# A change to a kernel

A Trainium2 kernel in raw Bass. Each change is traced through the code before it is run; then its result is given, and at the end why.

## The inputs

From the reference program:

~~~python
D_MODEL = 1024
BATCH = 1
SEQ = 256
DEPTH = 2
CTX_LEN = 256
GRID_W = 64
RET_HEADS = 4
RET_DK = 128
RET_DV = 128
RET_W = RET_HEADS * RET_DV
RET_CHUNK = 128
NA_HEADS = 8
NA_DH = 64
NA_W = NA_HEADS * NA_DH
NA_WIN_ROWS = 8
NA_WIN_COLS = 16
NA_ROW_BLOCK = 8
GQA_HEADS = 8
GQA_KV_HEADS = 2
GQA_DH = 64
GQA_W = GQA_HEADS * GQA_DH
GQA_KV_W = GQA_KV_HEADS * GQA_DH
Q_BLOCK = 128
ROPE_THETA = 10000.0
EPS = 1e-6
N_BRANCH = 3
IN_SPLITS = (RET_W, RET_W, RET_W, RET_W, NA_W, NA_W, NA_W, NA_W, GQA_W, GQA_KV_W, GQA_KV_W, GQA_W, N_BRANCH * D_MODEL)
IN_COLS = 4 * RET_W + 4 * NA_W + 2 * GQA_W + 2 * GQA_KV_W + N_BRANCH * D_MODEL
N_MIXERS = 2
N_A = (DEPTH + 1) // 2
N_B = DEPTH // 2
D_FF = 2816
LRU_WIDTH = D_MODEL
LRU_HEADS = 16
LRU_HEAD_DIM = LRU_WIDTH // LRU_HEADS
LRU_C = 8.0
CONV_WIDTH = 4
SG_WIDTH = D_MODEL
SG_HEADS = 8
SG_HEAD_DIM = SG_WIDTH // SG_HEADS
CHUNK = 128
NORM_EPS = 1e-6
_drawn_inputs = setup_inputs
def setup_inputs(seed=0):
    out = dict(first_inputs(seed))
    for name, value in second_inputs(seed + 1).items():
        if name != "x":
            out[name + "_2"] = value
    return out
def setup_inputs(seed=0):
    import zlib
    import numpy as np
    out = dict(_drawn_inputs(seed))
    spreads = {}
    factors = {'norm_w': 2.894,
     'ret_gn_w': 5.487,
     'na_rpb': 8.0,
     'q_norm_w': 8.0,
     'k_norm_w': 8.0,
     'rec_gate_a_b_2': 60.81,
     'rec_gate_x_b_2': 32.919,
     'sg_v_norm_2': 3.601}
    for name, (base, spread) in spreads.items():
        noise = np.random.default_rng([zlib.crc32(name.encode()), seed]).standard_normal(out[name].shape)
        drawn = base * np.exp(spread * noise) if base else spread * noise
        out[name] = jnp.asarray(drawn.astype(out[name].dtype))
    for name, factor in factors.items():
        out[name] = (out[name] * factor).astype(out[name].dtype)
    return out
~~~

## The kernel

This version passes the check below. Parts that the changes do not touch are left out, as marked.

~~~python
from contextlib import ExitStack
import numpy as np
import concourse.bass as bass
from concourse import mybir
F32 = mybir.dt.float32
F32R = mybir.dt.float32r
ALU = mybir.AluOpType
ACT = mybir.ActivationFunctionType
AX_X = mybir.AxisListType.X
P = 128
D = 1024
KC = D // P
SEQ = 256
BOTH = 2 * SEQ
DEPTH = 2
GRID_W = 64
# ... lines 17 to 20 left out
DH = 64
RPB_COLS = 31
D_FF = 2816
FC = D_FF // P
EPS = 1e-6
RAW = 6
SPLIT = 3
# ... lines 28 to 35 left out
    for layer in range(DEPTH):
        ada = [("ada", 0, n) for n in range(16, 24)] + [("ada", 1, n) for n in range(24)] if layer == 0 else []
# ... lines 38 to 55 left out
    for layer in range(DEPTH):
# ... lines 57 to 79 left out
        cols = slice(P * n, P * n + P)
        if kind == "ada":
            out[t] = column_tile(a["ada_w"][layer], cols)
        elif kind in ("gq", "gg"):
            out[t] = column_tile(a["w_in"][layer], IN_AT[kind] + GQA_COLS[n])
        elif kind in IN_AT:
# ... lines 86 to 88 left out
        elif kind in ("w_na_o", "w_ret_o"):
# ... lines 90 to 92 left out
        elif kind in ("ffn_g", "ffn_u"):
# ... lines 94 to 157 left out
def lay_out_bias(rpb):
    pad = np.pad(rpb, ((0, 0), (0, 0), (0, 0), (GRID_W - 16, GRID_W - 16)))
    shifted = np.stack([pad[..., GRID_W - 1 - q:2 * GRID_W - 1 - q] for q in range(GRID_W)], axis=3)
    by_row = np.stack([shifted[:, :, 5 - r:11 - r] for r in range(2)], axis=2)
# ... lines 162 to 174 stand in the diff
        self.dc, self.evac, self.f, self.first_half = dc, evac, f, first_half
        self.g, self.gate, self.h, self.half_n = g, gate, h, half_n
        self.hp, self.j, self.job, self.k = hp, j, job, k
        self.key_at, self.keys, self.layer, self.live = key_at, keys, layer, live
        self.m, self.m_n, self.mixer, self.norm = m, m_n, mixer, norm
        self.o_use, self.outs, self.part, self.s_use = o_use, outs, part, s_use
        self.slot, self.sq, self.src, self.t = slot, sq, src, t
        self.t_use, self.t_uses, self.tile, self.turn = t_use, t_uses, tile, turn
        self.u, self.up, self.what = u, up, what
class Schedule:
    def __init__(self):
        self.steps = []
        self.counts = {}
        self.uses = {}
        self.tile = 0
        self.half = 0
        self.background = []
        self.due = []
        self.bn = 0
    def count(self, kind):
        n = self.counts.get(kind, 0)
        self.counts[kind] = n + 1
        return n
    def use(self, bank):
        n = self.uses.get(bank, 0)
        self.uses[bank] = n + 1
        return n
    def add(self, kind, **fields):
        step = Step(kind=kind, n=self.count(kind), **fields)
        self.steps.append(step)
        return step
# ... lines 206 to 222 left out
    def product(self, what, src, n, blocks=KC, parts=(3, 3, 2), **fields):
        kind = TILES[self.tile][0]
        assert kind == what, (kind, what, self.tile)
        first_half = blocks < KC and self.half == 0
        job = Step(kind="job", n=self.use("G"), tile=self.tile, src=src, cols=n, blocks=blocks, what=what,
                   first_half=first_half, half_n=self.count("half") if first_half else None, **fields)
        base = 0 if blocks == KC else 4 * self.half
        if base == 0:
            self.split_ahead(self.tile)
        at = 0
# ... lines 233 to 242 left out
def schedule_layer(s, layer, h_norm):
    live = BOTH if layer == 0 else SEQ
    blocks = live // P
    groups = []
    first = {"h": h_norm}
    def src():
        return dict(src="h", norm=first.pop("h", None))
    def proj(what, n):
        return s.product(what, n=n, **src())
# ... lines 252 to 254 left out
        job = proj(name, BOTH)
# ... lines 256 to 263 left out
    def gate(name, g):
        job = proj(name, live)
        g.gate = s.add("gate", job=job, g=g, cols=live)
# ... lines 267 to 272 left out
        units = []
# ... lines 274 to 281 left out
        g.units = units
# ... lines 283 to 316 left out
        g.bias = s.add("bias", g=g)
# ... lines 318 to 323 left out
    ada = list(range(16, 24)) + [24 + n for n in range(24)] if layer == 0 else []
# ... lines 325 to 345 left out
        for dc in (2 * q, 2 * q + 1):
# ... lines 347 to 350 left out
        for i, dc in enumerate((2 * q, 2 * q + 1)):
# ... lines 352 to 363 left out
        job = proj(name, n)
# ... lines 365 to 392 left out
    norm = new_norm(s, live if layer == 0 else SEQ)
# ... lines 394 to 461 stand in the diff
    for n in range(KC):
        job = s.product("rec_y", n=SEQ, src="h", norm=None)
        s.add("rec_y", job=job, c=n)
        s.add("rec_decay", c=n)
    for n in range(KC):
        s.add("rec_root", c=n)
# ... lines 468 to 503 stand in the diff
    return (0 if i == 0 else 3 * i - 1) + (which == "u")
def block_kernel(nc, weights, params, consts, tokens, rpb, gate_a, gate_x, spatial, spatial_b, out):
# ... lines 506 to 508 left out
    with ctx:
        def sb(name, shape, dt=F32, stack=None):
            return (stack or ctx).enter_context(nc.sbuf_tensor(name, shape, dt))
        def sem(name):
            return ctx.enter_context(nc.semaphore(name))
# ... lines 514 to 517 left out
        h_hi = sb("h_hi", [P, KC, BOTH], F32R)
        h_lo = sb("h_lo", [P, KC, BOTH], F32R)
# ... lines 520 to 523 left out
        ada = sb("ada", [P, DEPTH, 24, 2])
        ada_a = sb("ada_a", [P, KC, 2])
        eps = sb("eps", [P, 1])
# ... lines 527 to 531 left out
        square = sb("square", [P, 2, BOTH])
        rstd = sb("rstd", [P, BOTH])
        scaled = sb("scaled", [P, 2, BOTH])
# ... lines 535 to 537 left out
        def C_(name):
            at = CONST_AT[name]
            return con[:, at:at + dict(CONSTS)[name]]
# ... lines 541 to 547 left out
        bias = hb("bias", [P, 2, 2, 6 * GRID_W])
# ... lines 549 to 574 left out
        mean_var = hb("mean_var", [P, 4, 2])
# ... lines 576 to 581 stand in the diff
        hid_lo = sb("hid_lo", [P, 2, SEQ], F32R)
# ... lines 583 to 585 left out
        rows_out = sb("rows_out", [P, 2, D])
        mixer = ExitStack()
        r_pad = sb("r_pad", [P, KC, SEQ + 3], stack=mixer)
# ... lines 589 to 591 left out
        y_act = sb("y_act", [P, KC, SEQ], stack=mixer)
# ... lines 593 to 595 left out
        sg_v = sb("sg_v", [P, KC, SEQ], stack=mixer)
        sg_u = sb("sg_u", [P, KC, SEQ], stack=mixer)
# ... lines 598 to 602 left out
        bank = [ctx.enter_context(nc.psum_tensor(f"bank{i}", [P, 512], F32)) for i in range(8)]
        G, S, T, O, M = bank[0:2], bank[2:4], bank[4:6], bank[6], bank[7]
# ... lines 605 to 607 left out
        tile_used = sem("tile_used")
        half_used = sem("half_used")
        g_free = [sem("g_free0"), sem("g_free1")]
        s_full, s_free = sem("s_full"), [sem("s_free0"), sem("s_free1")]
        t_full, t_free = sem("t_full"), [sem("t_free0"), sem("t_free1")]
        o_full, o_free = sem("o_full"), sem("o_free")
# ... lines 614 to 620 stand in the diff
        bias_landed, bias_ready = [sem("bias_landed0"), sem("bias_landed1")], sem("bias_ready")
        biased, max_ready, sum_ready = sem("biased"), sem("max_ready"), sem("sum_ready")
# ... lines 623 to 627 left out
        o_hi_ready, o_lo_ready = sem("o_hi_ready"), sem("o_lo_ready")
        head_rstd, qk_normed, cos_ready, rot_done = sem("head_rstd"), sem("qk_normed"), sem("cos_ready"), sem("rot_done")
# ... lines 630 to 635 stand in the diff
        ffn_added = sem("ffn_added")
        mix_zero, mix_landed = sem("mix_zero"), sem("mix_landed")
# ... lines 638 to 641 left out
        v_ready, v_normed, ws_cut = sem("v_ready"), sem("v_normed"), sem("ws_cut")
        mix_step = sem("mix_step")
        rows_stored = sem("rows_stored")
        def evacuated(job):
            return g_free[job.n % 2], job.n // 2 + 1
        def complete(job):
            return (half_used, job.half_n + 1) if job.first_half else (tile_used, job.tile + 1)
# ... lines 649 to 652 left out
        def residual_ready(up, k):
            if up.kind == "turn_in":
                return t_out(up.t_use)
            if up.kind in ("gated_residual", "plain_residual"):
# ... lines 657 to 663 stand in the diff
            if g.branch in ("gqa", "gqa_kv"):
# ... lines 665 to 668 left out
        def norm_weight(norm, k):
            name, row = norm.layer
            at = PARAM_AT[name] + KC * row + k
            return par[:, at:at + 1]
        def key_blocks(u):
            return range(u.key_at // P, u.key_at // P + u.keys // P)
        Q_SCALE = {"na": DH ** -0.5, "ret": 1.0}
        K_SCALE = {"na": 1.0, "ret": float(np.float32(P) ** np.float32(-0.5))}
        DECAY = 3 * P
        ffn_bank = [M, T[0], T[1], O]
        y_jobs = [st.job for st in steps if st.kind == "rec_y"]
        u_jobs = [st.job for st in steps if st.kind == "sg_u"]
# ... lines 681 to 702 left out
        def _(pool):
# ... lines 704 to 737 left out
            def merge_step(st):
# ... lines 739 to 742 left out
                pool.tensor_tensor(v, v, branch_sum[:, st.dc % 2, 0:st.cols], ALU.add).then_inc(added, 1)
            def spatial_weights_step(st):
# ... lines 745 to 751 stand in the diff
                if st.n == 0:
# ... lines 753 to 767 left out
            def rec_root_step(st):
                pool.wait_ge(root_out, st.n + 1)
# ... lines 770 to 776 stand in the diff
                if st.kind == "scores" and st.u.bias:
# ... lines 778 to 781 left out
        def _(act):
# ... lines 783 to 807 left out
            def turn_in_step(st):
                if st.k % 2:
                    return
                act.wait_ge(t_full, st.t_use + 1)
# ... lines 812 to 838 stand in the diff
                g, n = st.g, st.job.cols
                act.wait_ge(*complete(st.job))
                dst = g_buf(g, "q" if st.what == "query" else "k")
                scale = (Q_SCALE if st.what == "query" else K_SCALE)[g.branch]
# ... lines 843 to 906 left out
            def head_norm_step(st):
                n = st.cols
                act.wait_ge(m_full, st.m + 1)
                nc.scalar.activation(head_sq[:, 0:n], M[:, 0:n], ACT.Sqrt, bias=eps[:, 0:1]).then_inc(m_free, 1)
# ... lines 911 to 922 stand in the diff
                    nc.scalar.activation(hid_hi[:, i % 2, :], hidden[:, i % 2, :], ACT.Copy).then_inc(hid_hi_ready, 1)
                def round_(i, r=None):
# ... lines 925 to 928 left out
                    silu(i + 1, r)
# ... lines 930 to 935 stand in the diff
                peeled = 2 if t0 + 3 * FC == NT else 0
# ... lines 937 to 944 left out
            def rec_gates_step(st):
# ... lines 946 to 948 left out
                nc.scalar.activation(g_a[:, st.c, :], b[:, 0:SEQ], ACT.Sigmoid, bias=par[:, at_a:at_a + 1])\
# ... lines 950 to 963 stand in the diff
                scale = lam[:, 0, st.c:st.c + 1]
                nc.scalar.activation(th[:, st.c, :], g_a[:, st.c, :], ACT.Tanh, scale=scale).then_inc(decays, 1)
# ... lines 966 to 974 left out
            def mix_split(c, n):
# ... lines 976 to 992 stand in the diff
                    .then_inc(t_free[st.t_use % 2], 1)
            def sg_mix_step(st):
                mix_split(st.c, KC + st.n)
            run = {"split": split_step, "turn_in": turn_in_step, "square": square_step, "rms": rms_step,
                   "normed": normed_step, "evacuate": evacuate_step, "value_rows": value_rows_step,
# ... lines 998 to 1004 stand in the diff
                if st.kind in run:
                    run[st.kind](st)
        @block.vector
        def _(dve):
# ... lines 1009 to 1046 left out
            def ada_scale_step(st):
                at = PARAM_AT["norm_w"] + KC * st.layer
                dve.wait_ge(*evacuated(last_ada[st.layer]))
                for j in range(2):
# ... lines 1051 to 1059 stand in the diff
                    dve.wait_ge(rstd_ready, norm.n + 1)
                if st.h is not None and k >= 2:
                    dve.wait_ge(h_lo_ready, st.h - 1)
                if norm.how == "ada":
                    if k == 0:
                        dve.wait_ge(a_ready, 2 * norm.layer + 2)
                    for j in range(2):
                        at = slice(SEQ * j, SEQ * j + SEQ)
                        ins = dve.scalar_tensor_tensor(out=scaled[:, k % 2, at], in0=x[:, k, at],
# ... lines 1069 to 1092 stand in the diff
                if k == KC - 1:
                    h_low(st, c)
# ... lines 1095 to 1207 left out
            def rotate_step(st):
# ... lines 1209 to 1218 left out
                dve.wait_ge(cos_ready, st.n + 1)
                dve.wait_ge(m_free, st.m + 1)
# ... lines 1221 to 1229 stand in the diff
                    dve.tensor_tensor(hidden[:, i % 2, :], silu_g[:, i % 2, :], S[i % 2][:, 0:SEQ], ALU.mult)\
                        .then_inc(hid_ready, 1)
# ... lines 1232 to 1236 left out
                def round_(i, r=None):
                    a = t0 + 2 + 3 * i
# ... lines 1239 to 1249 stand in the diff
                with dve.Fori(0, (FC - 2 - peeled) // 2) as r:
                    round_(1, r)
                    round_(2, r)
                for i in range(FC - 1 - peeled, FC - 1):
                    round_(i)
# ... lines 1255 to 1268 stand in the diff
                w = [par[:, at + KC * i:at + KC * i + 1] for i in range(4)]
# ... lines 1270 to 1275 stand in the diff
                dve.tensor_scalar(dst, r_pad[:, c, 0:SEQ], w[0], par[:, b:b + 1], ALU.mult, ALU.add)\
                    .then_inc(conv_step, 1)
# ... lines 1278 to 1318 left out
            def sg_mix_step(st):
# ... lines 1320 to 1325 left out
                q = mix_t[:, c % 2, :].rearrange("p (t d) -> p t d", t=2)
                s = S[st.s_use % 2][:, 0:SEQ].rearrange("p (t d) -> p t d", t=2)
# ... lines 1328 to 1340 stand in the diff
                   "conv": conv_step_dve, "rec_decay": rec_decay_step, "rec_scan": rec_scan_step,
# ... lines 1342 to 1346 left out
        def _(pe):
# ... lines 1348 to 1397 left out
            def turn_in_step(st):
                pe.wait_ge(con_landed, 16)
                pe.wait_ge(tok_landed, 32)
                if st.t_use >= 2:
                    pe.wait_ge(t_free[st.t_use % 2], st.t_use // 2)
# ... lines 1403 to 1417 stand in the diff
                pe.wait_ge(f_ready, st.f + 1)
                pe.wait_ge(t_free[st.t_use % 2], st.t_use // 2)
# ... lines 1420 to 1504 left out
            def ffn_step(st):
                f, t0, norm = st.n, st.t, st.norm
                def up(i, which, r=None, first=False):
# ... lines 1508 to 1515 stand in the diff
                            pe.wait_ge(h_lo_ready, norm.chunks[k].h + 1)
                        ins = three(dst, (t % SPLIT, k), h_hi[:, k, 0:SEQ], h_lo[:, k, 0:SEQ], k == 0, k == KC - 1)
# ... lines 1518 to 1530 left out
                def round_(i, r=None):
                    up(i + 1, "g", r)
# ... lines 1533 to 1538 stand in the diff
                    round_(1, r)
                    round_(2, r)
                down(FC - 1, last=True)
            def rec_gates_step(st):
# ... lines 1543 to 1548 left out
                nc.tensor.matmul(s[:, SEQ:BOTH], gate_w[:, 1, st.c, :], r_conv[:, st.c, :], start=True, stop=True)\
# ... lines 1550 to 1555 stand in the diff
                    for h in range(4):
                        ins = nc.tensor.transpose(T[u % 2][:, P * h:P * h + P], ws[:, 4 * i + h, :], ident)
# ... lines 1558 to 1565 left out
            def sg_mix_step(st):
                pe.wait_ge(*t_out(st.turn.t_use))
                pe.wait_ge(s_free[st.s_use % 2], st.s_use // 2)
                for b in range(2):
# ... lines 1570 to 1576 stand in the diff
                   "rotate": rotate_step, "ffn": ffn_step, "rec_gates": rec_gates_step,
# ... lines 1578 to 1581 left out
def kernel(**inputs):
# ... lines 1583 to 1598 left out
    args = [nc.dram_tensor(f"in_{n}", v.shape, F32, kind="ExternalInput").ap() for n, v in arrays.items()]
    args.append(nc.dram_tensor("out", (SEQ, D), F32, kind="ExternalOutput").ap())
# ... lines 1601 to 1603 left out
~~~

## The check

Each version is built for the chip and then run in the instruction-level simulator with its race detector on. The run must end, and the outputs must be finite and agree with the reference within bounds. A version can fail by a data race, a semaphore race, a deadlock, NaN or inf, wrong values, a read of memory that it has not written, or a refusal by the build. The simulator fills memory that was never written with NaN and refuses most reads of bytes that still belong to an earlier tile. The race detector takes semaphore waits and drains, with what follows from them, as order. Queue order serves between TensorE's matmuls and transposes, except in the row-tile case below; on another engine it does not order a compute instruction's write after an earlier compute instruction's read, whatever the distance. It also counts as data races, when nothing orders them, two engines on one PSUM bank and 32-partition quadrant, reads included; two matmuls from different row tiles of one tiling mode into one bank and quadrant; and two Pool instructions in which different Q7 cores both read or both write the same 16 partitions, the cores being counted from each operand's start partition. A wait on an engine's compute instruction covers its earlier compute instructions. Most reads of SBUF or PSUM bytes last written under another tensor's name are refused, padding included.

## Change 1, to the kernel above

~~~diff
--- before.py
+++ after.py
@@ -162,13 +162,14 @@
     by_row = by_row.reshape(DEPTH, NA_HEADS // 2, 2, 2, 6, GRID_W, GRID_W)
     return by_row.transpose(0, 1, 3, 5, 2, 4, 6).reshape(DEPTH, NA_HEADS // 2, P, 2, 6 * GRID_W)
 class Step:
-    def __init__(self, kind, n, add_n=None, at=None, b=None, base=None, before=None, bias=None, blocks=None,
+    def __init__(self, kind, n, chunks=None, first=None, last=None, units=None, how=None, up_n=None, add_n=None, at=None, b=None, base=None, before=None, bias=None, blocks=None,
                  bn_at=None, br=None, branch=None, c=None, cols=None, dc=None, evac=None, f=None,
                  first_half=None, g=None, gate=None, h=None, half_n=None, hp=None, j=None, job=None, k=None,
                  key_at=None, keys=None, layer=None, live=None, m=None, m_n=None, mixer=None, norm=None,
                  o_use=None, outs=None, part=None, s_use=None, slot=None, sq=None, src=None, t=None,
                  t_use=None, t_uses=None, tile=None, turn=None, u=None, up=None, what=None):
         self.kind, self.n = kind, n
+        self.chunks, self.first, self.last, self.units, self.how, self.up_n = chunks, first, last, units, how, up_n
         self.add_n, self.at, self.b, self.base = add_n, at, b, base
         self.before, self.bias, self.blocks, self.bn_at = before, bias, blocks, bn_at
         self.br, self.branch, self.c, self.cols = br, branch, c, cols
@@ -394,68 +395,77 @@
     for dc in range(KC):
         job = s.product("w_out", n=live, src="m", norm=None)
         up = s.add("gated_residual", job=job, dc=dc, layer=layer, cols=live)
-        s.add("square", norm=norm, k=dc, up=up, sq=s.count("sq"))
-        if dc >= 1:
-            s.add("square_sum", norm=norm, k=dc - 1)
-    s.add("square_sum", norm=norm, k=KC - 1)
+        square(s, norm, dc, 1, up)
     if layer == 0:
         norm.cols = BOTH
     return norm
-def new_norm(s, cols):
-    norm = Step(kind="norm", n=s.count("norm"), cols=cols, m=s.use("M"))
-    return norm
-def finish_norm(s, norm, how, layer=None):
-    norm.how, norm.layer = how, layer
-    s.add("rms", norm=norm)
-    split = how in ("ada", "h")
-    norm.chunks = [s.add("normed", norm=norm, k=k, f=s.count("f") if split or how == "out" else None,
-                         h=s.count("h") if split else None, t_use=s.use("T") if how == "out" else None)
-                   for k in range(KC)]
-    return norm
-def squares(s, norm, ups):
-    for k in range(KC):
-        s.add("square", norm=norm, k=k, up=ups[k], sq=s.count("sq"))
-        if k >= 1:
-            s.add("square_sum", norm=norm, k=k - 1)
-    s.add("square_sum", norm=norm, k=KC - 1)
+def new_norm(s, cols, how=None, weight=None):
+    return Step("norm", s.count("norm"), cols=cols, m=s.use("M"), how=how, layer=weight, units=[], chunks=[])
+def square(s, norm, k, chunks, up):
+    st = s.add("square", norm=norm, k=k, blocks=chunks, up=up, first=not norm.units,
+               add_n=s.count("sq_add") if norm.units else None)
+    norm.units.append(st)
+def follow(s, norm, q, ups):
+    if norm.how == "h":
+        for k in (2 * q, 2 * q + 1):
+            norm.chunks.append(s.add("split_x", norm=norm, k=k, up=ups[k], h=s.count("h")))
+    square(s, norm, 2 * q, 2, ups[2 * q + 1])
+def normed(s, norm, k):
+    split = norm.how == "ada"
+    st = s.add("normed", norm=norm, k=k, f=s.count("f") if split or norm.how == "out" else None,
+               h=s.count("h") if split else None, t_use=s.use("T") if norm.how == "out" else None)
+    norm.chunks.append(st)
+    return st
 def build_schedule():
     s = Schedule()
     for t in range(AHEAD):
         s.add("split", t=t)
-    ups = [s.add("turn_in", k=k, t_use=s.use("T")) for k in range(KC)]
     norm = new_norm(s, BOTH)
-    squares(s, norm, ups)
+    for k in range(KC):
+        square(s, norm, k, 1, s.add("turn_in", k=k, t_use=s.use("T")))
+    s.add("rms", norm=norm)
     for n in range(16):
         job = s.product("ada", n=2, src="c", norm=None, parts=(8,))
         s.add("ada", job=job, at=n)
     for layer in range(DEPTH):
+        if layer:
+            s.add("rms", norm=norm)
+        norm.how, norm.layer = "ada", layer
         s.add("ada_scale", layer=layer)
-        finish_norm(s, norm, "ada", layer)
+        for k in range(KC):
+            normed(s, norm, k)
         norm = schedule_layer(s, layer, norm)
-    ups = finish_norm(s, norm, "residual", ("final_norm_w", 0)).chunks
+    norm.how, norm.layer = "residual", ("final_norm_w", 0)
+    s.add("rms", norm=norm)
+    before, norm = norm, new_norm(s, SEQ, "h", ("ffn1_norm", 0))
+    for q in range(KC // 2):
+        ups = [normed(s, before, k) for k in (2 * q, 2 * q + 1)]
+        follow(s, norm, q, [None] * (2 * q) + ups)
     for layer in range(DEPTH):
-        for f in (0, 1):
-            norm = new_norm(s, SEQ)
-            squares(s, norm, ups)
-            finish_norm(s, norm, "h", (f"ffn{f + 1}_norm", layer))
-            ffn = s.add("ffn", t=s.tile, norm=norm)
-            s.tile += 3 * FC
-            ups = [ffn] * KC
-            if f == 0:
-                norm = new_norm(s, SEQ)
-                squares(s, norm, ups)
-                finish_norm(s, norm, "h", ("mix_norm", layer))
-                ups = (schedule_recurrent if layer == 0 else schedule_spatial)(s, norm)
-    norm = new_norm(s, SEQ)
-    squares(s, norm, ups)
-    finish_norm(s, norm, "out", ("final_norm", 0))
+        norm = schedule_ffn(s, norm, "h", ("mix_norm", layer))
+        mixer = schedule_recurrent if layer == 0 else schedule_spatial
+        norm = mixer(s, norm, ("ffn2_norm", layer))
+        norm = schedule_ffn(s, norm, *((("h", ("ffn1_norm", 1))) if layer == 0 else ("out", ("final_norm", 0))))
+    s.add("rms", norm=norm)
+    for k in range(KC):
+        normed(s, norm, k)
     s.add("store")
     assert s.tile == NT
     return s
-def schedule_recurrent(s, norm):
+def schedule_ffn(s, norm, how, weight):
+    ffn = s.add("ffn", t=s.tile, norm=norm, job=s.uses["G"], s_use=s.uses["S"])
+    s.tile += 3 * FC
+    after = new_norm(s, SEQ, how, weight)
+    for q in range(KC // 2):
+        up = s.add("ffn_residual", u=ffn, k=q)
+        follow(s, after, q, [up] * KC)
+    return after
+def schedule_recurrent(s, norm, weight):
     for n in range(KC):
         job = s.product("rec_r", n=SEQ, src="h", norm=norm if n == 0 else None)
-        s.add("conv", job=job, c=n)
+        if n == 0:
+            s.add("rms", norm=norm)
+        s.add("conv", job=job, c=n, norm=norm)
         if n >= 1:
             s.add("rec_gates", c=n - 1, s_use=s.use("S"))
     s.add("rec_gates", c=KC - 1, s_use=s.use("S"))
@@ -468,36 +478,37 @@
         s.add("rec_scan", c=n)
     for n in range(KC):
         s.add("rec_out", c=n)
-    return mixer_out(s, "rec_o", 0)
-def schedule_spatial(s, norm):
+    return mixer_out(s, "rec_o", 0, weight)
+def schedule_spatial(s, norm, weight):
     def mix(c):
         turn = s.add("sg_turn", c=c, t_use=s.use("T"))
         s.add("sg_mix", c=c, turn=turn, s_use=s.use("S"))
     s.add("spatial_weights", t_uses=[s.use("T"), s.use("T")])
-    vnorm = new_norm(s, SEQ)
+    vnorm = new_norm(s, SEQ, "v", ("sg_v_norm", 0))
     for n in range(KC):
         job = s.product("sg_v", n=SEQ, src="h", norm=norm if n == 0 else None)
-        s.add("sg_v", job=job, c=n, norm=vnorm, sq=s.count("sq"))
-        if n >= 1:
-            s.add("square_sum", norm=vnorm, k=n - 1)
-    s.add("square_sum", norm=vnorm, k=KC - 1)
-    vnorm.how, vnorm.layer = "v", ("sg_v_norm", 0)
-    s.add("rms", norm=vnorm)
-    vnorm.chunks = []
+        if n == 0:
+            s.add("rms", norm=norm)
+        square(s, vnorm, n, 1, s.add("sg_v", job=job, c=n, norm=norm))
     for n in range(KC):
         job = s.product("sg_u", n=SEQ, src="h", norm=None)
+        if n == 0:
+            s.add("rms", norm=vnorm)
         s.add("sg_u", job=job, c=n)
-        vnorm.chunks.append(s.add("normed", norm=vnorm, k=n, h=None))
+        normed(s, vnorm, n)
         if n >= 1:
             mix(n - 1)
     mix(KC - 1)
-    return mixer_out(s, "sg_o", 1)
-def mixer_out(s, what, mixer):
+    return mixer_out(s, "sg_o", 1, weight)
+def mixer_out(s, what, mixer, weight):
+    norm = new_norm(s, SEQ, "h", weight)
     ups = []
     for n in range(KC):
         job = s.product(what, n=SEQ, src="mix", norm=None, mixer=mixer)
         ups.append(s.add("plain_residual", job=job, dc=n))
-    return ups
+        if n % 2:
+            follow(s, norm, n // 2, ups)
+    return norm
 def ffn_tile(which, i):
     if which == "o":
         return 3 * i + 4 if i < FC - 1 else 3 * FC - 1
@@ -576,6 +587,7 @@
         ret_rs = hb("ret_rs", [P, 4])
         hybrid.close()
         branch_sum = square
+        sum_sq = scaled[:, 0, :]
         silu_g = sb("silu_g", [P, 2, SEQ])
         hidden = sb("hidden", [P, 2, SEQ])
         hid_hi = sb("hid_hi", [P, 2, SEQ], F32R)
@@ -614,7 +626,7 @@
         m_full, m_free = sem("m_full"), sem("m_free")
         par_landed, con_landed, tok_landed = sem("par_landed"), sem("con_landed"), sem("tok_landed")
         set_up_dve, set_up_act, set_up_pool = sem("set_up_dve"), sem("set_up_act"), sem("set_up_pool")
-        squared, sq_used = sem("squared"), sem("sq_used")
+        squared, sq_added = sem("squared"), sem("sq_added")
         rstd_ready = sem("rstd_ready")
         f_ready, shifted, h_hi_ready, h_lo_ready = sem("f_ready"), sem("shifted"), sem("h_hi_ready"), sem("h_lo_ready")
         renormed, ada_half, a_ready = sem("renormed"), sem("ada_half"), sem("a_ready")
@@ -630,6 +642,8 @@
         added = sem("added")
         m_hi_ready, m_lo_ready = sem("m_hi_ready"), sem("m_lo_ready")
         residual_half = sem("residual_half")
+        gate_scaled, silu_scaled = sem("gate_scaled"), sem("silu_scaled")
+        v_rows, u_ready = sem("v_rows"), sem("u_ready")
         silu_ready, hid_ready, hid_hi_ready, hid_lo_ready = (
             sem("silu_ready"), sem("hid_ready"), sem("hid_hi_ready"), sem("hid_lo_ready"))
         ffn_out = sem("ffn_out")
@@ -657,7 +671,14 @@
                 return evacuated(up.job)
             if up.kind == "normed":
                 return renormed, k + 1
-            return ffn_added, 4 * up.n + k // 2 + 1
+            if up.kind == "sg_v":
+                return v_rows, up.c + 1
+            return ffn_added, up.n + 1
+        def square_of(st):
+            n = st.blocks * st.norm.cols
+            return sum_sq[:, 0:n] if st.first else square[:, st.add_n % 2, 0:n]
+        def rstd_of(norm):
+            return scaled[:, 1, 0:SEQ] if norm.how == "v" else rstd[:, 0:norm.cols]
         def g_buf(g, which):
             if which == "q":
                 return q_s[:, g.slot, :]
@@ -745,7 +766,29 @@
                 pool.wait_ge(mix_landed, 6 * 16)
                 pool.affine_select(out=ws[:, :, :], in_=ws[:, :, :], compare_op=ALU.is_ge, fill=0.0, base=0,
                                    pattern=[[0, KC], [-1, P]], channel_multiplier=1).then_inc(ws_cut, 1)
+            def square_step(st):
+                if st.first:
+                    return
+                pool.wait_ge(squared, st.n + 1)
+                n = st.blocks * st.norm.cols
+                if st.add_n:
+                    pool.wait_ge(sq_added, st.add_n)
+                pool.tensor_tensor(sum_sq[:, 0:n], sum_sq[:, 0:n], square_of(st), ALU.add).then_inc(sq_added, 1)
             def ffn_step(st):
+                mixer_parameters(st)
+                f = st.n
+                pool.wait_ge(rstd_ready, st.norm.n + 1)
+                def scale_silu(i, r=None):
+                    cnt = 0 if r is None else r * 2
+                    pool.wait_ge(silu_ready, cnt + (FC * f + i + 1))
+                    v = silu_g[:, i % 2, :]
+                    pool.tensor_tensor(v, v, rstd[:, 0:SEQ], ALU.mult).then_inc(silu_scaled, 1)
+                scale_silu(0)
+                scale_silu(1)
+                with pool.Fori(0, (FC - 2) // 2) as r:
+                    scale_silu(2, r)
+                    scale_silu(3, r)
+            def mixer_parameters(st):
                 if st.n % 2:
                     return
                 pool.wait_ge(h_lo_ready, st.norm.chunks[KC - 1].h + 1)
@@ -770,7 +813,7 @@
                 pool.wait_ge(gated_ready, st.n + 1)
                 v = g_x[:, st.c, :]
                 pool.tensor_tensor(v, v, th[:, st.c, :], ALU.mult).then_inc(bx_ready, 1)
-            run = {"bias": bias_step, "decay": decay_step, "ret_out": ret_out_step,
+            run = {"square": square_step, "bias": bias_step, "decay": decay_step, "ret_out": ret_out_step,
                    "rotate": rotate_step, "merge": merge_step, "spatial_weights": spatial_weights_step,
                    "ffn": ffn_step, "rec_gates": rec_gates_step, "rec_root": rec_root_step}
             for st in steps:
@@ -812,27 +855,29 @@
                 nc.scalar.activation(x[:, st.k, :], T[st.t_use % 2][:, :], ACT.Copy).then_inc(t_free[st.t_use % 2], 1)
             def square_step(st):
                 act.wait_ge(*residual_ready(st.up, st.k))
-                if st.k >= 2:
-                    act.wait_ge(sq_used, (KC - 1) * st.norm.n + st.k - 1)
-                c = st.norm.cols
-                nc.scalar.activation(square[:, st.k % 2, 0:c], x[:, st.k, 0:c], ACT.Square).then_inc(squared, 1)
+                if st.add_n is not None and st.add_n >= 2:
+                    act.wait_ge(sq_added, st.add_n - 1)
+                c, n = st.norm.cols, st.blocks
+                src = sg_v[:, st.k:st.k + n, :] if st.norm.how == "v" else x[:, st.k:st.k + n, 0:c]
+                nc.scalar.activation(square_of(st).rearrange("p (a b) -> p a b", a=n), src, ACT.Square)\
+                    .then_inc(squared, 1)
             def rms_step(st):
-                c = st.norm.cols
-                act.wait_ge(m_full, st.norm.m + 1)
-                nc.scalar.activation(rstd[:, 0:c], M[:, 0:c], ACT.Sqrt, bias=eps[:, 0:1]).then_inc(m_free, 1)
+                norm = st.norm
+                act.wait_ge(m_full, norm.m + 1)
+                nc.scalar.activation(rstd_of(norm), M[:, 0:norm.cols], ACT.Sqrt, bias=eps[:, 0:1]).then_inc(m_free, 1)
+            def split_x_step(st):
+                act.wait_ge(*residual_ready(st.up, st.k))
+                nc.scalar.activation(h_hi[:, st.k, 0:SEQ], x[:, st.k, 0:SEQ], ACT.Copy, scale=norm_weight(st.norm, st.k))\
+                    .then_inc(h_hi_ready, 1)
             def normed_step(st):
                 norm, k = st.norm, st.k
-                if norm.how == "ada":
-                    act.wait_ge(f_ready, st.f + 1)
-                    for j in range(2):
-                        v = scaled[:, k % 2, SEQ * j:SEQ * j + SEQ]
-                        nc.scalar.activation(v, v, ACT.Identity, bias=ada[:, norm.layer, k, j:j + 1])\
-                            .then_inc(shifted, 1)
-                    act.wait_ge(shifted, 2 * (KC * norm.layer + k + 1))
-                elif norm.how == "h":
-                    act.wait_ge(f_ready, st.f + 1)
-                else:
+                if norm.how != "ada":
                     return
+                act.wait_ge(f_ready, st.f + 1)
+                for j in range(2):
+                    v = scaled[:, k % 2, SEQ * j:SEQ * j + SEQ]
+                    nc.scalar.activation(v, v, ACT.Identity, bias=ada[:, norm.layer, k, j:j + 1]).then_inc(shifted, 1)
+                act.wait_ge(shifted, 2 * (KC * norm.layer + k + 1))
                 nc.scalar.activation(h_hi[:, k, 0:norm.cols], scaled[:, k % 2, 0:norm.cols], ACT.Copy)\
                     .then_inc(h_hi_ready, 1)
             def evacuate_step(st):
@@ -911,12 +956,9 @@
             def ffn_step(st):
                 f, t0 = st.n, st.t
                 def silu(i, r=None):
-                    up = 0 if r is None else r * 6
                     cnt = 0 if r is None else r * 2
-                    act.wait_ge(tile_used, up + (t0 + ffn_tile("g", i) + 1))
-                    if i >= 2:
-                        act.wait_ge(hid_ready, cnt + (FC * f + i - 1))
-                    nc.scalar.activation(silu_g[:, i % 2, :], G[i % 2][:, 0:SEQ], ACT.Silu).then_inc(silu_ready, 1)
+                    act.wait_ge(gate_scaled, cnt + (FC * f + i + 1))
+                    nc.scalar.activation(silu_g[:, i % 2, :], silu_g[:, i % 2, :], ACT.Silu).then_inc(silu_ready, 1)
                 def hid(i, r=None):
                     cnt = 0 if r is None else r * 2
                     act.wait_ge(hid_ready, cnt + (FC * f + i + 1))
@@ -930,6 +972,7 @@
                     if r is not None or a + 4 < NT:
                         split(a + 4, r)
                 split(t0 + 2, None)
+                rms_step(st)
                 split(t0 + 3, None)
                 silu(0)
                 round_(0)
@@ -950,14 +993,6 @@
                     .then_inc(gates_ready, 1)
                 nc.scalar.activation(g_x[:, st.c, :], b[:, SEQ:BOTH], ACT.Sigmoid, bias=par[:, at_x:at_x + 1])\
                     .then_inc(s_free[st.s_use % 2], 1)
-            def conv_step_act(st):
-                act.wait_ge(*complete(st.job))
-                nc.scalar.activation(r_pad[:, st.c, 3:], G[st.job.n % 2][:, 0:SEQ], ACT.Copy)\
-                    .then_inc(g_free[st.job.n % 2], 1)
-            def rec_y_step(st):
-                act.wait_ge(*complete(st.job))
-                nc.scalar.activation(y_act[:, st.c, :], G[st.job.n % 2][:, 0:SEQ], ACT.Copy)\
-                    .then_inc(g_free[st.job.n % 2], 1)
             def rec_decay_step(st):
                 act.wait_ge(gates_ready, st.c + 1)
                 act.wait_ge(set_up_dve, 10)
@@ -976,17 +1011,13 @@
                 act.wait_ge(mix_ready, n + 1)
                 nc.scalar.activation(mix_hi[:, c, :], mix_t[:, n % 2, :], ACT.Copy).then_inc(mix_hi_ready, 1)
             def sg_v_step(st):
-                act.wait_ge(*complete(st.job))
-                nc.scalar.activation(sg_v[:, st.c, :], G[st.job.n % 2][:, 0:SEQ], ACT.Gelu_apprx_tanh)\
-                    .then_inc(g_free[st.job.n % 2], 1)
                 act.wait_ge(*evacuated(st.job))
-                if st.c >= 2:
-                    act.wait_ge(sq_used, (KC - 1) * st.norm.n + st.c - 1)
-                nc.scalar.activation(square[:, st.c % 2, 0:SEQ], sg_v[:, st.c, :], ACT.Square).then_inc(squared, 1)
+                v = sg_v[:, st.c, :]
+                nc.scalar.activation(v, v, ACT.Gelu_apprx_tanh).then_inc(v_rows, 1)
             def sg_u_step(st):
-                act.wait_ge(*complete(st.job))
-                nc.scalar.activation(sg_u[:, st.c, :], G[st.job.n % 2][:, 0:SEQ], ACT.Gelu_apprx_tanh)\
-                    .then_inc(g_free[st.job.n % 2], 1)
+                act.wait_ge(*evacuated(st.job))
+                v = sg_u[:, st.c, :]
+                nc.scalar.activation(v, v, ACT.Gelu_apprx_tanh).then_inc(u_ready, 1)
             def sg_turn_step(st):
                 act.wait_ge(t_full, st.t_use + 1)
                 nc.scalar.activation(sg_vt[:, st.c % 2, :], T[st.t_use % 2][:, 0:SEQ], ACT.Copy)\
@@ -998,7 +1029,7 @@
                    "gate": gate_step, "merge_gate": merge_gate_step, "merge": merge_step, "scores": scores_step,
                    "turn_probs": turn_probs_step, "turn_out": turn_out_step, "decay": decay_step,
                    "head_evacuate": head_evacuate_step, "head_norm": head_norm_step, "ffn": ffn_step,
-                   "rec_gates": rec_gates_step, "conv": conv_step_act, "rec_y": rec_y_step, "rec_decay": rec_decay_step, "rec_root": rec_root_step,
+                   "rec_gates": rec_gates_step, "split_x": split_x_step, "rec_decay": rec_decay_step, "rec_root": rec_root_step,
                    "rec_out": rec_out_step, "sg_v": sg_v_step, "sg_u": sg_u_step, "sg_turn": sg_turn_step,
                    "sg_mix": sg_mix_step}
             for st in steps:
@@ -1051,9 +1082,28 @@
                     dve.scalar_tensor_tensor(out=ada_a[:, :, j], in0=ada[:, st.layer, KC:2 * KC, j], scalar=1.0,
                                              in1=par[:, at:at + KC], op0=ALU.add, op1=ALU.mult).then_inc(a_ready, 1)
             def rms_step(st):
-                c = st.norm.cols
-                dve.wait_ge(m_free, st.norm.m + 1)
-                dve.reciprocal(rstd[:, 0:c], rstd[:, 0:c]).then_inc(rstd_ready, 1)
+                norm = st.norm
+                dve.wait_ge(m_free, norm.m + 1)
+                dve.reciprocal(rstd_of(norm), rstd_of(norm)).then_inc(rstd_ready, 1)
+            def split_x_step(st):
+                k = st.k
+                dve.wait_ge(*residual_ready(st.up, k))
+                dve.wait_ge(h_hi_ready, st.h + 1)
+                dve.scalar_tensor_tensor(out=h_lo[:, k, 0:SEQ], in0=x[:, k, 0:SEQ], scalar=norm_weight(st.norm, k),
+                                         in1=h_hi[:, k, 0:SEQ].bitcast(F32), op0=ALU.mult, op1=ALU.subtract)\
+                    .then_inc(h_lo_ready, 1)
+            def scaled_product(st, dst, norm=None):
+                if norm is not None:
+                    dve.wait_ge(rstd_ready, norm.n + 1)
+                dve.wait_ge(*complete(st.job))
+                dve.tensor_tensor(dst, G[st.job.n % 2][:, 0:SEQ], rstd[:, 0:SEQ], ALU.mult)\
+                    .then_inc(g_free[st.job.n % 2], 1)
+            def rec_y_step(st):
+                scaled_product(st, y_act[:, st.c, :])
+            def sg_v_step(st):
+                scaled_product(st, sg_v[:, st.c, :], st.norm)
+            def sg_u_step(st):
+                scaled_product(st, sg_u[:, st.c, :])
             def normed_step(st):
                 norm, k, c = st.norm, st.k, st.norm.cols
                 if k == 0:
@@ -1069,24 +1119,23 @@
                                                        scalar=ada_a[:, k, j:j + 1], in1=rstd[:, at],
                                                        op0=ALU.mult, op1=ALU.mult)
                     ins.then_inc(f_ready, 1)
-                elif norm.how in ("h", "out"):
-                    if norm.how == "out" and k >= 2:
+                elif norm.how == "out":
+                    if k >= 2:
                         dve.wait_ge(t_full, st.t_use - 1)
                     dve.scalar_tensor_tensor(out=scaled[:, k % 2, 0:c], in0=x[:, k, 0:c], scalar=norm_weight(norm, k),
                                              in1=rstd[:, 0:c], op0=ALU.mult, op1=ALU.mult).then_inc(f_ready, 1)
-                    if norm.how == "out":
-                        dve.wait_ge(t_full, st.t_use + 1)
-                        dve.tensor_copy(rows_out[:, :, P * k:P * k + P],
-                                        T[st.t_use % 2][:, 0:SEQ].rearrange("p (t d) -> p t d", t=2))\
-                            .then_inc(t_free[st.t_use % 2], 1)
-                        return
+                    dve.wait_ge(t_full, st.t_use + 1)
+                    dve.tensor_copy(rows_out[:, :, P * k:P * k + P],
+                                    T[st.t_use % 2][:, 0:SEQ].rearrange("p (t d) -> p t d", t=2))\
+                        .then_inc(t_free[st.t_use % 2], 1)
+                    return
                 elif norm.how == "residual":
                     dve.scalar_tensor_tensor(out=x[:, k, 0:SEQ], in0=x[:, k, 0:SEQ], scalar=norm_weight(norm, k),
                                              in1=rstd[:, 0:SEQ], op0=ALU.mult, op1=ALU.mult).then_inc(renormed, 1)
                     return
                 else:
                     dve.scalar_tensor_tensor(out=sg_v[:, k, :], in0=sg_v[:, k, :], scalar=norm_weight(norm, k),
-                                             in1=rstd[:, 0:SEQ], op0=ALU.mult, op1=ALU.mult).then_inc(v_normed, 1)
+                                             in1=rstd_of(norm), op0=ALU.mult, op1=ALU.mult).then_inc(v_normed, 1)
                     return
                 if k >= 1:
                     h_low(norm.chunks[k - 1], c)
@@ -1221,9 +1270,16 @@
                 dve.tensor_tensor(dst[:, 0:SEQ], head_rows[:, st.n % 2, 0:SEQ], head_sq[:, 0:SEQ], ALU.add).then_inc(rot_done, 1)
             def ffn_step(st):
                 f, t0 = st.n, st.t
+                def gate(i, r=None):
+                    cnt, up = (0, 0) if r is None else (r * 2, r * 6)
+                    dve.wait_ge(tile_used, up + (t0 + ffn_tile("g", i) + 1))
+                    if i >= 2:
+                        dve.wait_ge(hid_ready, cnt + (FC * f + i - 1))
+                    dve.tensor_tensor(silu_g[:, i % 2, :], G[i % 2][:, 0:SEQ], rstd[:, 0:SEQ], ALU.mult)\
+                        .then_inc(gate_scaled, 1)
                 def mult(i, r=None):
                     cnt, up = (0, 0) if r is None else (r * 2, r * 6)
-                    dve.wait_ge(silu_ready, cnt + (FC * f + i + 1))
+                    dve.wait_ge(silu_scaled, cnt + (FC * f + i + 1))
                     dve.wait_ge(tile_used, up + (t0 + ffn_tile("u", i) + 1))
                     if i >= 2:
                         dve.wait_ge(hid_lo_ready, cnt + (FC * f + i - 1))
@@ -1239,11 +1295,15 @@
                     split(a + 2, r)
                     low(i, r)
                     split(a + 3, r)
+                    gate(i + 1, r)
                     if r is not None or a + 4 < NT:
                         split(a + 4, r)
                     mult(i + 1, r)
                 split(t0 + 2)
+                rms_step(st)
                 split(t0 + 3)
+                dve.wait_ge(rstd_ready, st.norm.n + 1)
+                gate(0)
                 mult(0)
                 round_(0)
                 peeled = 2 if t0 + 3 * FC == NT else 0
@@ -1255,14 +1315,15 @@
                 low(FC - 1)
                 if t0 + 3 * FC - 1 + AHEAD < NT:
                     split(t0 + 3 * FC - 1 + AHEAD)
-                for q in range(4):
-                    if q < 3:
-                        dve.wait_ge(ffn_out, 3 * f + q + 1)
-                    else:
-                        dve.wait_ge(tile_used, t0 + 3 * FC)
-                    v = x[:, 2 * q:2 * q + 2, 0:SEQ]
-                    dve.scalar_tensor_tensor(out=v, in0=ffn_bank[q][:, :].rearrange("p (c t) -> p c t", c=2),
-                                             scalar=0.5, in1=v, op0=ALU.mult, op1=ALU.add).then_inc(ffn_added, 1)
+            def ffn_residual_step(st):
+                q, ffn = st.k, st.u
+                if q < 3:
+                    dve.wait_ge(ffn_out, 3 * ffn.n + q + 1)
+                else:
+                    dve.wait_ge(tile_used, ffn.t + 3 * FC)
+                v = x[:, 2 * q:2 * q + 2, 0:SEQ]
+                dve.scalar_tensor_tensor(out=v, in0=ffn_bank[q][:, :].rearrange("p (c t) -> p c t", c=2),
+                                         scalar=0.5, in1=v, op0=ALU.mult, op1=ALU.add).then_inc(ffn_added, 1)
             def conv_step_dve(st):
                 c = st.c
                 at = PARAM_AT["rec_conv_w"] + c
@@ -1270,6 +1331,7 @@
                 b = PARAM_AT["rec_conv_b"] + c
                 if c == 0:
                     dve.memset(r_pad[:, :, 0:3], 0.0).then_inc(mix_step, 1)
+                scaled_product(st, r_pad[:, c, 3:], st.norm)
                 dve.wait_ge(*evacuated(st.job))
                 dve.wait_ge(mix_step, 1)
                 dst = r_conv[:, c, :]
@@ -1328,13 +1390,14 @@
                 dve.tensor_tensor(q, s, ws_b[:, c, :].unsqueeze(1).to_broadcast([P, 2, P]), ALU.add)\
                     .then_inc(s_free[st.s_use % 2], 1)
                 dve.wait_ge(*s_out(st.s_use))
-                dve.wait_ge(*evacuated(u_jobs[c]))
+                dve.wait_ge(u_ready, c + 1)
                 dve.tensor_tensor(mix_t[:, c % 2, :], mix_t[:, c % 2, :], sg_u[:, c, :], ALU.mult)\
                     .then_inc(mix_ready, 1)
                 mix_low(c, KC + st.n)
             run = {"split": lambda st: split(st.t), "turn_in": turn_in_step, "ada": ada_step,
                    "ada_scale": ada_scale_step, "rms": rms_step, "normed": normed_step, "value_turn": value_turn_step,
-                   "gate": gate_step, "merge": merge_step, "gated_residual": gated_residual_step,
+                   "split_x": split_x_step, "rec_y": rec_y_step, "sg_v": sg_v_step, "sg_u": sg_u_step,
+                   "ffn_residual": ffn_residual_step, "gate": gate_step, "merge": merge_step, "gated_residual": gated_residual_step,
                    "plain_residual": plain_residual_step, "scores": scores_step, "turn_probs": turn_probs_step,
                    "values": values_step, "turn_out": turn_out_step, "ret_scores": ret_scores_step,
                    "ret_out": ret_out_step, "head_norm": head_norm_step, "rotate": rotate_step, "ffn": ffn_step,
@@ -1403,15 +1466,16 @@
                 for b in range(4):
                     ins = nc.tensor.transpose(T[st.t_use % 2][:, P * b:P * b + P], tok[:, b, P * st.k:P * st.k + P], ident)
                 ins.then_inc(t_full, 1)
-            def square_sum_step(st):
+            def rms_step(st):
                 norm = st.norm
-                c = norm.cols
-                pe.wait_ge(squared, st.n + 1)
-                if st.k == 0 and norm.m:
+                c, units = norm.cols, norm.units
+                pe.wait_ge(sq_added, units[-1].add_n + 1)
+                if norm.m:
                     pe.wait_ge(m_free, norm.m)
-                ins = nc.tensor.matmul(M[:, 0:c], C_("mean_all"), square[:, st.k % 2, 0:c], start=(st.k == 0),
-                                       stop=(st.k == KC - 1))
-                ins.then_inc(m_full if st.k == KC - 1 else sq_used, 1)
+                for j in range(units[0].blocks):
+                    ins = nc.tensor.matmul(M[:, 0:c], C_("mean_all"), sum_sq[:, c * j:c * j + c], start=(j == 0),
+                                           stop=(j == units[0].blocks - 1))
+                ins.then_inc(m_full, 1)
             def normed_step(st):
                 if st.norm.how != "out":
                     return
@@ -1508,8 +1572,11 @@
                     t = t0 + ffn_tile(which, i)
                     base, cnt = (0, 0) if r is None else (r * 6, r * 2)
                     pe.wait_ge(lo_ready, base + (t + 1))
-                    if i >= 2:
-                        pe.wait_ge(silu_ready if which == "g" else hid_ready, cnt + (FC * f + i - 1))
+                    if i < 2:
+                        bank_free, uses = (g_free, st.job) if which == "g" else (s_free, st.s_use)
+                        pe.wait_ge(bank_free[i], (uses + 1 - i) // 2)
+                    else:
+                        pe.wait_ge(gate_scaled if which == "g" else hid_ready, cnt + (FC * f + i - 1))
                     dst = (G if which == "g" else S)[i % 2][:, 0:SEQ]
                     for k in range(KC):
                         if first:
@@ -1533,6 +1600,7 @@
                     up(i + 1, "u", r)
                     down(i, r)
                 up(0, "g", first=True)
+                rms_step(st)
                 up(0, "u")
                 round_(0)
                 with pe.Fori(0, (FC - 2) // 2) as r:
@@ -1550,6 +1618,7 @@
                     .then_inc(s_full, 1)
             def spatial_weights_step(st):
                 pe.wait_ge(ws_cut, 1)
+                pe.wait_ge(ffn_added, 4 * 3)
                 for i in range(2):
                     u = st.t_uses[i]
                     pe.wait_ge(t_free[u % 2], u // 2)
@@ -1570,7 +1639,7 @@
                     ins = nc.tensor.matmul(S[st.s_use % 2][:, P * b:P * b + P], sg_vt[:, st.c % 2, P * b:P * b + P],
                                            ws_t[:, st.c, :], start=True, stop=True)
                 ins.then_inc(s_full, 1)
-            run = {"product": product_step, "turn_in": turn_in_step, "square_sum": square_sum_step,
+            run = {"product": product_step, "turn_in": turn_in_step, "rms": rms_step,
                    "normed": normed_step, "value_turn": value_turn_step, "scores": scores_step,
                    "turn_probs": turn_probs_step, "values": values_step, "turn_out": turn_out_step,
                    "ret_scores": ret_scores_step, "ret_out": ret_out_step, "head_norm": head_norm_step,
~~~

### Trace

1. Hunks in diff order.
 - `Step`: fields `chunks, first, last, units, how, up_n`.
 - Scheduler: `square`, `follow` and `normed` replace `squares` and `finish_norm`. `new_norm` claims an M use early. `schedule_ffn`, the mixers and `mixer_out` return the next norm.
 - Buffers: `sum_sq = scaled[:, 0, :]`. The "v" norm's rstd goes to `scaled[:, 1, 0:SEQ]`.
 - Semaphores: `sq_used` becomes `sq_added`. New: `gate_scaled`, `silu_scaled`, `v_rows`, `u_ready`.
 - Pool: adds the squares and multiplies `silu_g` by `rstd`.
 - ACT: squares two chunks at once, `split_x` writes `h_hi`, silu and gelu run in place, conv and rec_y evacuations go.
 - DVE: `split_x` writes `h_lo`, `scaled_product` evacuates G, `gate` added, `ffn_residual` is its own step.
 - PE: one `rms_step` on M, new bank waits in `up`, `ffn_added` wait before the spatial transposes.

2. Algebra. `split_x` makes h = x·w without rstd. Conv, rec_y, sg_v and sg_u multiply G by `rstd`. In the FFN, `gate` gives g·rstd, silu follows, Pool multiplies by `rstd`, then `mult` takes raw S: silu(g·rstd)·rstd·u, which is right. `h_lo` is x·w − h_hi, so the split still carries the residue. M sums `mean_all` over j = 0, 1 of `sum_sq[:, c*j:c*j+c]` with c = 256; eight chunks folded in pairs cover 512 columns, exactly one row of `scaled`. Values agree.

3. Does a two-block square read a chunk too early? After the residual norm it waits `renormed, k + 1` with k = 2q, only 2q+1, yet reads `x[:, 2q:2q+2]`. `follow` places `split_x` for 2q+1 ahead of it on ACT, whose wait is `renormed >= 2q+2`. That closes it. With mixer residuals the `up` is `ups[2q+1]`; with the FFN, `ffn_added >= up.n + 1` covers both chunks. The "out" norm has no `split_x`, but its `up` is an `ffn_residual`, so it is covered too.

4. Square counters. The first norm has adds 0..6, the next 7..13. Add 7 uses `square[:, 1]` and waits `sq_added >= 6`, so add 5, the last add of squares to read that slot, is done. Pool waits `squared >= st.n + 1`, with `n` counting first squares too, so the `sum_sq` seed is included. It also waits `sq_added >= add_n` for its own previous add. PE waits `units[-1].add_n + 1`. The count is consistent, and one engine increments each semaphore.

5. Is `sum_sq` overwritten while live? A first square carries no `sq_added` wait. For the v norm it waits `v_rows`, which follows DVE `sg_v`, `rstd_ready`, `m_free`, and the matmul that read `sum_sq`. For mixer_out it follows a residual downstream of the v norm. After an FFN it follows `ffn_added`, and that FFN held the rms. In the layers, ada `normed` k=0 writes `scaled[:, 0]` only after `rstd_ready`; the next first square waits a w_out residual, downstream of `h_lo_ready`. The "out" norm likewise waits `rstd_ready`. Closed.

6. M order. M uses are claimed in order: mix norm in `schedule_ffn`, v norm in `schedule_spatial`, next norm in `mixer_out`. The rms steps come in the same order, so `m_free >= norm.m` and `rstd_ready >= norm.n + 1` match. In the FFN M is also `ffn_bank[0]`. PE does `up(0,"g")`, `rms_step`, `up(0,"u")`, `round_(0)`, and `down(0)` needs hidden(0): `m_free`, `rstd_ready`, `gate_scaled`, `silu_ready`, `silu_scaled`, `hid_ready`, then its split. ACT's read of M is therefore done. The next norm's M matmul needs squares after all four `ffn_added`, so DVE's read of M is done.

7. FFN trips (FC = 22).
 - `gate` runs for 0, 1, then in the loop 2..21, or 2..19 plus two peeled. Pool does 0, 1 and 10 × 2 = 22. Both give 22 per FFN, matching `FC * f`.
 - Trip r=0: `gate(2)` waits `hid_ready >= 22f+1`, meaning mult(0) has read slot 0. PE `up(2,"g")` waits `gate_scaled >= 22f+1`, so G[0] is read.
 - Middle r=5: `gate(12)` waits 10+22f+1 = 22f+11, meaning mult(10). Last r=9 (unpeeled), `gate(21)`: 18+22f+2 = 22f+20, mult(19). Right slots.
 - For i<2, `(uses+1-i)//2` gives bank 0 the ceiling and bank 1 the floor of the uses. Right.

8. Can the FFN queues lock? DVE order per round is split(a+2), low, split(a+3), gate(i+1), split(a+4), mult(i+1). `gate(1)` needs tile t0+2 used, whose split came first. ACT's silu(1) needs gate(1), which lies before DVE's split(a+4), so waiting there for ACT makes no circle. ACT lines 925 to 928 are partly unseen, but the printed silu sits before ACT's `if r is not None or a + 4 < NT` split. At the start, both engines do split(t0+2), rms, split(t0+3); PE's rms follows only `up(0,"g")`, which uses tile t0. Pool's adds precede its `ffn_step`, and `mixer_parameters` waits printed only for `h_lo_ready`, produced before the FFN. Lines 753 to 767 are left out. No cycle shows.

9. `rstd` overwritten under its readers? ACT rewrites it after `m_full`, which follows squares of the next x. That x follows DVE's products in the mixer, and in the FFN the `silu_scaled` increments that cover Pool's reads. For sg_u the v norm uses `scaled[:, 1]`, so `rstd` survives. DVE's reciprocal waits `m_free`. Closed.

10. h buffers. ACT writes `h_hi` while PE may read it? In mixer_out the residual waits `complete(job)` of a `mix` product, later than all h products; the Trainium skill's TensorE page says matmuls complete in program order. After an FFN, `ffn_added` follows `ffn_out`, after every `up`. DVE `split_x` waits both the residual and `h_hi_ready >= h+1`. `f_ready` is now raised only by ada and out chunks, and `f` is counted only for them.

11. Banks after the FFN. Rec_r into G needs `h_lo_ready`, after all gates. Spatial transposes touch T[0], T[1], which `ffn_residual` q=1,2 reads; `ffn_added >= 4*3` is the third FFN's last addition (n=2). S users follow products. Out transposes follow rms after all squares.

12. In-place gelu. DVE writes `sg_v`, ACT waits `evacuated`, raises `v_rows`; DVE's normalising write follows the v rstd, hence after ACT's square. `sg_u` goes DVE, ACT, then `u_ready >= c+1`. `r_pad[3:]` is written by DVE and read after `evacuated`. `y_act` is read in left-out lines; `y_jobs` is kept with the same g_free counts.

13. Operands. ACT Copy with a `[P,1]` scale: the Trainium skill's ScalarE page gives ACTIVATE per-partition pointer scales, though it notes separate Copy operand handling; some doubt remains. DVE ops read at most one PSUM input. Pool's are all SBUF and span all 128 partitions. No buffer grows; four semaphores are added and one renamed.

14. Weighing: no fault was found. The riskiest new access is the two-chunk square under a `renormed` wait one short, closed by the preceding `split_x` wait on ACT; next is the T reuse, closed by `ffn_added >= 12`. Residual doubt lies in the left-out Pool, rec_out and round lines. The forecast is a pass.

Verdict before the run: it passes the check (chance of passing: 82 in 100).

### Result

The version passed the check.

## Why change 1 passed

A near version failed with a data race:

~~~text
PsumBankConflict: PSUM bank conflict (core 0): PE WRITE(bank0) and the earlier DVE READ(bank0) both use PSUM bank 0, partitions 0-31, and nothing orders them: the earlier instruction is DVE instruction #1340 and engine PE is only synchronized with DVE instructions through #1339.
Prior Instruction I-6118 : DVE TensorTensor wait:S[tile_used]>=309 out=[dt.float32@x_set+3072:[[4096, 128], [1, 256]]] in=[dt.float32@bank0_set:[[512, 128], [1, 256]], dt.float32@x_set+3072:[[4096, 128], [1, 256]]] op=AluOpType.add  update:S[g_free0]++1
[cut]
~~~

From that version to this one:

~~~diff
--- before.py
+++ after.py
@@ -454,5 +454,5 @@
     return s
 def schedule_ffn(s, norm, how, weight):
-    ffn = s.add("ffn", t=s.tile, norm=norm)
+    ffn = s.add("ffn", t=s.tile, norm=norm, job=s.uses["G"], s_use=s.uses["S"])
     s.tile += 3 * FC
     after = new_norm(s, SEQ, how, weight)
@@ -1573,5 +1573,8 @@
                     base, cnt = (0, 0) if r is None else (r * 6, r * 2)
                     pe.wait_ge(lo_ready, base + (t + 1))
-                    if i >= 2:
+                    if i < 2:
+                        bank_free, uses = (g_free, st.job) if which == "g" else (s_free, st.s_use)
+                        pe.wait_ge(bank_free[i], (uses + 1 - i) // 2)
+                    else:
                         pe.wait_ge(gate_scaled if which == "g" else hid_ready, cnt + (FC * f + i - 1))
                     dst = (G if which == "g" else S)[i % 2][:, 0:SEQ]
@@ -1616,4 +1619,5 @@
             def spatial_weights_step(st):
                 pe.wait_ge(ws_cut, 1)
+                pe.wait_ge(ffn_added, 4 * 3)
                 for i in range(2):
                     u = st.t_uses[i]
~~~

The weak place is the entry to an FFN. `split_x` does not wait for its norm's `rstd`, so chunk 0 of `h_hi` and `h_lo` is ready while later residuals are still being added. `up(0, "g", first=True)` waits chunk by chunk on `h_lo_ready`, and its k = 0 matmul already writes `G[0]`.

In the near version that matmul had no other bank wait. The message shows PE writing bank0 while DVE #1340, an add into `x_set+3072`, reads it. With 512 columns per chunk that is chunk 6, the residual that raises `g_free0`. PE was ordered only through #1339.

Here `job=s.uses["G"]` is recorded and `pe.wait_ge(bank_free[i], (uses + 1 - i) // 2)` waits for every evacuation that raises the bank's semaphore: the ceiling of half the uses for bank 0, the floor for bank 1. The gate reads of an earlier FFN do not raise `g_free`; they stand before `split_x` on DVE, so `h_lo_ready` orders them. The same line covers `S`. Before the change, h came from `x` times `rstd`, after squares of all eight chunks, so every residual had already left G.

The rule is the check's: two engines on one PSUM bank and quadrant need an order. The Trainium skill's PSUM page gives the same hazard as `PSUM_COLLISION`.

The same diff adds `pe.wait_ge(ffn_added, 4 * 3)` for the T banks. No run of a version without that line alone is shown.

On a chip. No chip run of this version is shown, and a pass in the simulator leaves that open.

The trace in hindsight. The forecast was right. Step 7 holds the deciding line: it works out `(uses+1-i)//2` correctly but never says which read it guards, the mixer's chunk 6 residual on bank0. Step 14 ranks the `renormed` wait and the T reuse above it, so the main risk was closed without being named. One sentence of step 5 is too wide: the `mixer_out` residual is downstream of the v norm only in the spatial mixer. The recurrent mixer has no v norm, and there the residual is downstream of the mix norm's `rms`, through the products that DVE multiplies by `rstd`, so `sum_sq` is still safe. 

Recounted: 22 gates per FFN, waits 22f+11 and 22f+20, and `ffn_added` 12 as the third FFN's last add all hold. Steps 8 and 10 rested partly on left-out lines, the ACT round and where `ffn_out` is raised. The pass settles step 13's doubt about Copy with a `[P, 1]` scale for the build and simulator only, and shows that the left-out Pool lines hide no deadlock there.

To carry over. When a norm's scaling is moved behind the matmul, so that its inputs become ready chunk by chunk, check every PSUM bank the next stage writes first against the last evacuation of that bank, since the old wait on the whole norm no longer orders them.
